# A change to a kernel

A Trainium2 kernel in raw Bass. Each change is traced through the code before it is run; then its result is given, and at the end why.

## The inputs

From the reference program:

~~~python
D_MODEL = 1024
BATCH = 1
SEQ = 2048
DEPTH = 1
DEC_BATCH = 8
DEC_SEQ = 1
PAST_LEN = 8192
PAGE_SIZE = 128
MIX_WIDTH = D_MODEL
ATT_WIDTH = MIX_WIDTH // 2
SSM_WIDTH = MIX_WIDTH - ATT_WIDTH
HEAD_DIM = 64
N_ATT_HEADS = ATT_WIDTH // HEAD_DIM
SSM_GROUP_CH = 16
N_SSM_GROUPS = SSM_WIDTH // SSM_GROUP_CH
SSM_STATE = 64
IN_WIDTH = 3 * ATT_WIDTH + SSM_WIDTH
D_FF = 2816
CONV_W = 3
Q_BLOCK = 128
RMS_EPS = 1e-6
DT_MIN = 1e-3
DT_MAX = 1e-1
SB_BIAS_INIT = -6.0
kernel_name = "hymba_stickbreak_s5_convffn_step"
~~~

The reference program's inputs, by name, type and shape:

~~~text
x_prompt: float32 [1, 2048, 1024]
x_sample: float32 [8, 1, 1024]
cache_k: float32 [1, 640, 128, 8, 64]
cache_v: float32 [1, 640, 128, 8, 64]
state_ssm_re: float32 [1, 8, 32, 64]
state_ssm_im: float32 [1, 8, 32, 64]
state_ffn_conv: float32 [1, 8, 2, 2816]
page_table: int32 [8, 64]
g_pre_mix: float32 [1, 1024]
w_in: float32 [1, 1024, 2048]
sb_bias: float32 [1, 8]
g_att_out: float32 [1, 512]
lam_re: float32 [1, 32, 64]
lam_im: float32 [1, 32, 64]
log_dt: float32 [1, 32]
b_re: float32 [1, 32, 64, 16]
b_im: float32 [1, 32, 64, 16]
c_re: float32 [1, 32, 16, 64]
c_im: float32 [1, 32, 16, 64]
d_skip: float32 [1, 32, 16]
w_glu: float32 [1, 512, 512]
g_ssm_out: float32 [1, 512]
w_out: float32 [1, 1024, 1024]
g_post_mix: float32 [1, 1024]
g_pre_ffn: float32 [1, 1024]
w_gate: float32 [1, 1024, 2816]
w_up: float32 [1, 1024, 2816]
conv_w: float32 [1, 3, 2816]
conv_b: float32 [1, 2816]
w_down: float32 [1, 2816, 1024]
g_post_ffn: float32 [1, 1024]
~~~

## The kernel

This version passes the check below. Parts that the changes do not touch are left out, as marked.

~~~python
import math
from contextlib import ExitStack
import concourse.bass as bass
from concourse import mybir
F32 = mybir.dt.float32
F32R = mybir.dt.float32r
I32 = mybir.dt.int32
ALU = mybir.AluOpType
ACT = mybir.ActivationFunctionType
AX = mybir.AxisListType
P = 128
D = 1024
KD = D // P
T = 2048
NS = 8
NT = T + NS
H, HD = 8, 64
AW = H * HD
QT = AW // P
G, GC, NP = 32, 16, 64
PAIRS = G // 2
L = 8
NC = T // L
# ... lines 24 to 26 left out
NPG = 64
CH = 512
NCH = T // CH
# ... lines 30 to 39 left out
            self.nc.all_engine_barrier()
    def sb(self, name, shape, dt=F32):
        return self.ctx.enter_context(self.nc.sbuf_tensor(f"{self.name}_{name}", shape, dt))
    def far(self, name, shape, dt=F32):
        return self.ctx.enter_context(self.nc.sbuf_tensor(f"{self.name}_{name}", shape, dt, side="right"))
    def ps(self, name, shape):
        return self.ctx.enter_context(self.nc.psum_tensor(f"{self.name}_{name}", shape, F32))
    def sem(self, name):
        self.signals.append(self.nc.alloc_semaphore(name=f"{self.name}_{name}"))
        return self.signals[-1]
    def sems(self, name, n):
        return [self.sem(f"{name}{i}") for i in range(n)]
def rsqrt_mean(pool, own, count, out, mean, eps, mhalf):
    pool.tensor_tensor(out, mean, eps, ALU.add).then_inc(own, 1)
    pool.wait_ge(own, count + 1)
    return pool.tensor_tensor(out, out, mhalf, ALU.pow)
def stage_project(nc, A, keep, later):
    with ExitStack() as outer:
        mo = Stage(nc, outer, "project")
        xh, xl = mo.sb("xh", [P, KD, NT], F32R), mo.sb("xl", [P, KD, NT], F32R)
        project_qku(nc, A, keep, xh, xl)
        pre = ssm_tables(nc, later)
        project_v(nc, A, keep, xh, xl, pre)
    return pre
def project_qku(nc, A, keep, xh, xl):
# ... lines 65 to 74 stand in the diff
        xg = m.sb("xg", [P, 2, KD, P])
        w = {x: m.sb(f"w{x}", [P, KD, P]) for x in "qku"}
        wh, wl = ({x: m.sb(f"w{x}{part}", [P, KD, P], F32R) for x in "qku"} for part in ("h", "l"))
        qu_sb = m.sb("qu_sb", [P, NT])
        bank = m.ps("bank", [P, 8, CH])
        ident, mhalf, eps = keep["ident"], keep["mhalf"], keep["eps"]
        x_loaded = m.sems("x_loaded", XS)
        g_loaded = m.sem("g_loaded")
        squared, rms_steps, rms_ready = m.sem("squared"), m.sem("rms_steps"), m.sem("rms_ready")
        normed, turned, gained, x_hi, x_lo = (m.sem(n) for n in ("normed", "turned", "gained", "x_hi", "x_lo"))
        w_hi, w_lo = ({x: m.sem(f"w{x}_{part}") for x in "qku"} for part in ("hi", "lo"))
        w_loaded = {x: m.sem(f"w{x}_loaded") for x in "qku"}
        w_used = m.sem("w_used")
        chunk_ready, qk_evac, u_evac = m.sem("chunk_ready"), m.sem("qk_evac"), m.sem("u_evac")
        q_stored, k_stored, u_stored = m.sem("q_stored"), m.sem("k_stored"), m.sem("u_stored")
        k_turned, k_copied, ktok_stored = m.sem("k_turned"), m.sem("k_copied"), m.sem("ktok_stored")
        consts = m.sem("consts")
# ... lines 92 to 121 stand in the diff
                                 ktok).then_inc(ktok_stored, 16)
                    sp.dma_start(A["k_sample"][0, :, 0].rearrange("b h d -> b (h d)")[:, bass.ds(i * P, P)],
                                 kstok).then_inc(ktok_stored, 16)
                with sp.Fori(0, QT - 1) as i:
                    for n, x in enumerate("qku"):
                        sp.wait_ge(w_lo[x], i + 1)
                        sp.dma_start(w[x][:], w_in[:, :, bass.ds((i + 1) * P + w_col[x], P)]).then_inc(w_loaded[x], 16)
                    store_k(i)
                store_k(QT - 1)
                sp.wait_ge(ktok_stored, 32 * QT)
                for done in (q_stored, k_stored, u_stored):
                    sp.wait_ge(done, 16 * QT)
            @block.gpsimd
            def _(pool):
                pool.memset(ident[:], 0.0).then_inc(consts, 1)
                pool.memset(mhalf[:], -0.5).then_inc(consts, 1)
                pool.memset(eps[:], EPS).then_inc(consts, 1)
# ... lines 139 to 179 stand in the diff
                        o, n = chunk(tc)
# ... lines 181 to 195 stand in the diff
                    act.wait_ge(u_evac, (i + 1) * PER)
                    act.dma_start(A["uT"][bass.ds(i * P, P), :], qu_sb[:]).then_inc(u_stored, 16)
# ... lines 198 to 238 stand in the diff
                        split("q", i + 1)
                        split("k", i + 1)
                    dve.wait_ge(q_stored, i * 16 + 16)
                    for tc in range(PER):
                        o, n = chunk(tc)
                        dve.wait_ge(chunk_ready, i * 15 + 2 * PER + tc + 1)
                        if tc < NCH:
                            dve.tensor_copy(u3[:, :, tc * (CH // L):(tc + 1) * (CH // L)],
                                            bank[:, tc, :].rearrange("p (k t) -> p t k", t=L)).then_inc(u_evac, 1)
                        else:
                            dve.tensor_copy(qu_sb[:, o:o + n], bank[:, tc, 0:n]).then_inc(u_evac, 1)
                    dve.wait_ge(ktok_stored, i * 32)
                    for b in range(4):
                        dve.wait_ge(k_turned, i * 5 + b + 1)
                        dve.tensor_copy(ktok[:, 4 * b:4 * b + 4, :],
                                        bank[:, 5 + b % 2, :].rearrange("p (n c) -> p n c", c=P)).then_inc(k_copied, 1)
                    dve.wait_ge(k_turned, i * 5 + 5)
# ... lines 256 to 291 stand in the diff
                            if n == 0:
# ... lines 293 to 308 stand in the diff
    b_raw = m.far("b_raw", [P, 2, PAIRS, GC])
    cT = m.far("cT", [P, 2, PAIRS, GC])
    dT = m.far("dT", [GC, G])
    lam = m.far("lam", [P, 3, PAIRS])
    sm = m.far("sm", [P, 24, PAIRS])
    e_base = m.far("e_base", [P, PAIRS])
    ang = m.far("ang", [P, 4, PAIRS])
    cnt = m.far("cnt", [P, 4, PAIRS])
    sc = m.far("sc", [P, 4, PAIRS])
    rho8 = m.far("rho8", [P, PAIRS])
    pw = m.far("pw", [P, 2, L + 1, PAIRS])
    pwd = m.far("pwd", [P, 2, L + 1, PAIRS])
    bb = m.far("bb", [P, 2, PAIRS, GC])
    CL = m.far("CL", [P, 2, PAIRS, L + 1, GC])
    tmp = m.far("tmp", [P, 2, PAIRS // 2 * (L + 1) * GC])
    turn_by = m.far("turn_by", [P, 6, PAIRS])
    raw = bb[0:PAIRS].rearrange("p r a c -> p (r a c)").rearrange("p (n q) -> p n q", q=P)
    c_raw = tmp[:, 0, 0:2 * QT * P].rearrange("p (n j q) -> p n j q", n=2, j=QT)
    return dict(m=m, raw=raw, c_raw=c_raw, ldt=ldt, b_raw=b_raw, cT=cT, dT=dT, lam=lam, sm=sm, e_base=e_base, ang=ang, cnt=cnt, sc=sc, rho8=rho8, pw=pw, pwd=pwd, bb=bb, CL=CL, tmp=tmp, turn_by=turn_by)
def project_v(nc, A, keep, xh, xl, pre):
    with ExitStack() as ctx:
        m = Stage(nc, ctx, "v")
        WS, VS = KD, 4
        wvh, wvl = m.sb("wvh", [P, KD, AW], F32R), m.sb("wvl", [P, KD, AW], F32R)
        vtok = m.sb("vtok", [P, VS, AW])
        v_bank = m.ps("bank", [P, 4, AW])
        bank = m.ps("bank_pre", [P, 3, CH])
        ident = keep["ident"]
# ... lines 337 to 339 left out
        w_loaded, w_hi, w_lo = m.sems("w_loaded", KD), m.sem("w_hi"), m.sem("w_lo")
# ... lines 341 to 346 left out
        TILES = T // P + 1
        with nc.Block() as block:
            @block.sync
            def _(sp):
                def load_w(k):
                    if k >= WS:
                        sp.wait_ge(w_lo, k - WS + 1)
                    sp.dma_start(wv[:, k % WS, :], A["w_in"][0, k * P:(k + 1) * P, 2 * AW:3 * AW]).then_inc(w_loaded[k], 16)
                for k in range(WS):
                    load_w(k)
                for n, x in enumerate(("lam_re", "lam_im")):
                    sp.dma_start(raw[:, n, :], A[x][0].rearrange("(a t) p -> a (t p)", t=2)).then_inc(params, 16)
                sp.dma_start(ldt[:], A["log_dt"][0].rearrange("(a t) -> a t", t=2)).then_inc(params, 16)
                for k in range(WS, KD):
                    load_w(k)
                for n, x in enumerate(("c_re", "c_im")):
# ... lines 363 to 365 left out
                for n, x in enumerate(("b_re", "b_im")):
# ... lines 367 to 369 left out
                for t in range(TILES):
                    n = P if t < T // P else NS
                    sp.wait_ge(v_copied, t + 1)
                    dst = A["v_prompt"][0, 0].rearrange("(n p) h d -> n p (h d)", p=P)[t] if t < T // P else \
# ... lines 374 to 388 left out
            def _(act):
                for k in range(KD):
                    act.wait_ge(w_loaded[k], 16)
                    act.activation(wvh[:, k, :], wv[:, k % WS, :], ACT.Copy).then_inc(w_hi, 1)
                for t in range(TILES):
                    n = P if t < T // P else NS
# ... lines 395 to 397 left out
                    act.activation(vtok[0:n, t % VS, :], v_bank[0:n, t % 4, :], ACT.Copy).then_inc(v_copied, 1)
# ... lines 399 to 402 left out
            def _(dve):
                for k in range(KD):
                    dve.wait_ge(w_hi, k + 1)
                    dve.tensor_tensor(wvl[:, k, :], wv[:, k % WS, :], wvh[:, k, :].bitcast(F32), ALU.subtract).then_inc(w_lo, 1)
# ... lines 407 to 415 left out
                def cmul(out_re, out_im, a_re, a_im, b_re, b_im, t0, t1, t2, t3):
# ... lines 417 to 420 left out
                    free(tt(out_re, t0, t1, ALU.subtract))
                    chain(tt(out_im, t2, t3, ALU.add))
                dve.wait_ge(params, 48)
                dve.tensor_copy(raw[:, 2, :].rearrange("a (t p) -> a t p", t=2), ldt[:, :, None].to_broadcast([PAIRS, 2, NP])
# ... lines 425 to 431 left out
                dve.nop().then_inc(a_ready, 1)
                chain(ts(sm[:, 16, :], sm[:, 2, :], float(L), None, ALU.mult))
                dve.nop().then_inc(a8_ready, 1)
                chain(tt(ang[:, 0, :], lim, dt, ALU.mult))
                chain(ts(ang[:, 1, :], ang[:, 0, :], float(L), None, ALU.mult))
                def reduce_angle(x, n):
                    chain(ts(n, x, 1 / (2 * math.pi), ROUND, ALU.mult, ALU.add))
                    chain(ts(n, n, -ROUND, None, ALU.add))
                    for part in TWO_PI:
                        chain(stt(x, n, -part, x, ALU.mult, ALU.add))
# ... lines 442 to 445 left out
                dve.nop().then_inc(ang_ready, 1)
                for n in range(2):
                    dve.wait_ge(c_turned, n + 1)
                    for half in range(2):
                        rows = slice(half * NP, half * NP + NP)
                        src = bank[rows, 1 + n, :].rearrange("p (a t c) -> p a t c", t=2, c=GC)[:, :, half, :]
                        free(dve.tensor_copy(cT[rows, n], src))
# ... lines 453 to 461 left out
                for a, n in ((1, 1), (2, 2), (4, 4)):
                    by = [pw[:, r, a, :][:, None, :].to_broadcast([P, n, PAIRS]) for r in range(2)]
# ... lines 464 to 478 left out
                chain(tt(s(13), s(10), s(11), ALU.subtract))
# ... lines 480 to 483 left out
                wide = lambda x: x[:, :, None].to_broadcast([P, PAIRS, GC])
                cmul(bb[:, 0], bb[:, 1], b_raw[:, 0], b_raw[:, 1], wide(s(14)), wide(s(15)), *small)
                def over_steps(out, x, y, px, py, n, op, negate):
                    half = PAIRS // 2
                    by_t = lambda z: z[:, :, None, :].to_broadcast([P, half, n, GC])
                    by_c = lambda z: z.rearrange("p t a -> p a t")[:, :, :, None].to_broadcast([P, half, n, GC])
# ... lines 490 to 493 left out
                    if negate:
                        chain(stt(out, tmp[:, 0, 0:size], -1.0, tmp[:, 1, 0:size], ALU.mult, ALU.subtract))
# ... lines 496 to 498 left out
                for z in range(2):
                    pa = slice(z * (PAIRS // 2), (z + 1) * (PAIRS // 2))
                    flat = lambda r: CL[:, r, pa].rearrange("p a t c -> p (a t c)")
                    powers = [pw[:, r, :, pa] for r in range(2)]
                    over_steps(flat(0), cT[:, 0, pa], cT[:, 1, pa], powers[0], powers[1], n, ALU.subtract, False)
                    over_steps(flat(1), cT[:, 0, pa], cT[:, 1, pa], powers[1], powers[0], n, ALU.add, True)
                dve.nop().then_inc(cl_ready, 1)
                dve.wait_ge(dve_steps, done[0])
            @block.tensor
            def _(pe):
                for t in range(TILES):
                    n = P if t < T // P else NS
                    if t >= 4:
                        pe.wait_ge(v_copied, t - 3)
                    for k in range(KD):
                        if t == 0:
                            pe.wait_ge(w_lo, k + 1)
                        for z, (x, w) in enumerate(((xh, wvh), (xh, wvl), (xl, wvh))):
# ... lines 517 to 519 left out
                    if t == 0:
                        pe.wait_ge(ldt_wide, 1)
                        for n in range(3):
                            last = pe.transpose(bank[:, 0, n * PAIRS:(n + 1) * PAIRS], raw[:, n, :], ident[0:PAIRS, 0:PAIRS])
                        last.then_inc(lam_turned, 1)
                    if t == 1:
                        pe.wait_ge(bc_loaded, 16 * 7)
                        for n in range(2):
                            for j in range(QT):
                                last = pe.transpose(bank[:, 1 + n, j * P:(j + 1) * P], c_raw[:, n, j, :], ident[:])
# ... lines 530 to 535 left out
def stage_ssm(nc, A, keep, pre):
    with ExitStack() as ctx:
        m = Stage(nc, ctx, "ssm")
        ident = keep["ident"]
# ... lines 540 to 560 left out
        bank = m.ps("bank2", [P, 8, CH])
# ... lines 562 to 571 left out
        hs_done, fin_turned, fin_copied, stored = (m.sem(n) for n in ("hs_done", "fin_turned", "fin_copied", "ssm_stored"))
        with nc.Block() as block:
            @block.sync
            def _(sp):
                for n, x in enumerate(("state_ssm_re", "state_ssm_im")):
# ... lines 577 to 581 left out
                sp.dma_start(U_all[(L - 1) * GC:L * GC, :, NC:NC + NS], uT[:, :, T:NT]).then_inc(u_loaded, 16)
                sp.dma_start(U_all[0:GC, :, NC + NS:UC], uT[:, :, T:NT]).then_inc(u_loaded, 16)
# ... lines 584 to 588 left out
                for q in range(QT):
                    sp.wait_ge(z_ready, 8 * (q + 1))
                    gs = slice(8 * q, 8 * q + 8)
                    for t in range(L):
                        sp.dma_start(zT[:, gs, t * NC:(t + 1) * NC], ZS[t * GC:(t + 1) * GC, gs, 0:NC]).then_inc(stored, 16)
                    sp.dma_start(zT[:, gs, T:NT], ZS[0:GC, gs, Y_S:UC]).then_inc(stored, 16)
                sp.wait_ge(fin_copied, 10)
                for n, x in enumerate(("ssm_re_prompt", "ssm_im_prompt")):
                    sp.dma_start(A[x][0, 0].rearrange("(a t) p -> a (t p)", t=2), fin_p[:, n, :]).then_inc(stored, 16)
                for n, x in enumerate(("ssm_re_sample", "ssm_im_sample")):
                    sp.dma_start(A[x][0].rearrange("b g p -> b (g p)"), fin_s[:, n, :]).then_inc(stored, 16)
                sp.wait_ge(stored, 16 * (QT * (L + 1) + 4))
            @block.gpsimd
            def _(pool):
# ... lines 603 to 638 left out
                pool.nop().then_inc(pool_phase, 1)
# ... lines 640 to 643 left out
                for a in range(PAIRS):
# ... lines 645 to 651 left out
                    tt(Hs[:, 0, a, 1:NC + 1], r_(4), r_(5), ALU.subtract).then_inc(spun, 1)
                    pool.wait_ge(spun, 3 * a + 3)
                    pool.nop().then_inc(h_ready, 1)
            @block.scalar
            def _(act):
                for j in range(8):
                    act.wait_ge(w_ready, j + 1)
                    act.activation(W[:, 8 * (j // 2) + j % 2:8 * (j // 2) + 8:2, :], bank[0:GC, j % 2, :].rearrange("p (g q) -> p g q", g=4),
                                   ACT.Copy).then_inc(w_copied, 1)
                for n in range(8):
                    act.wait_ge(bl_turned, n + 1)
                    act.activation(BLT[:, n // 4, 4 * (n % 4):4 * (n % 4) + 4, :],
                                   bank[:, 2 + n % 2, :].rearrange("p (a q) -> p a q", a=4), ACT.Copy).then_inc(bl_copied, 1)
# ... lines 665 to 668 left out
            def _(dve):
# ... lines 670 to 700 left out
                dve.nop().then_inc(bl_ready, 1)
# ... lines 702 to 728 left out
                for a in range(PAIRS):
# ... lines 730 to 743 left out
                    tt(r_(2), r_(2), r_(3), ALU.subtract).then_inc(scan_steps, 1)
# ... lines 745 to 762 left out
                dve.nop().then_inc(hs_done, 1)
# ... lines 764 to 839 left out
PP = 2
# ... lines 841 to 847 left out
def stage_attention(nc, A, keep):
# ... lines 849 to 852 left out
    def cols(u):
# ... lines 854 to 859 left out
    with ExitStack() as ctx:
        m = Stage(nc, ctx, "att")
        ident = keep["ident"]
# ... lines 863 to 870 left out
        S = m.sb("S", [P, 2, CH])
# ... lines 872 to 892 left out
        bank = m.ps("bank3", [P, 8, CH])
# ... lines 894 to 896 left out
        loaded, consts, wide_set = m.sem("loaded3"), m.sem("consts3"), m.sem("wide_set")
# ... lines 898 to 936 left out
        with nc.Block() as block:
            @block.sync
            def _(sp):
                sp.dma_start(table_in, A["page_table"][:, :].rearrange("(o b) r -> o b r", o=1)).then_inc(table_loaded, 16)
                sp.dma_start(bias_all[:], A["sb_bias"].to_broadcast([P, H])).then_inc(loaded, 16)
                sp.dma_start(qsT[:, :, 0:NS], A["qT"].rearrange("(j p) n -> p j n", p=P)[:, :, T:NT]).then_inc(loaded, 16)
# ... lines 943 to 945 left out
                def load_qk(b, c):
                    i = NCH - 1 - c
                    if not (isinstance(b, int) and b == 0):
                        sp.wait_ge(qk_lo, (b - 1) * 2 * NCH + 2 * (i + 1))
                        sp.nop().then_inc(waited, 1)
# ... lines 951 to 954 left out
                def load_v_head(b, c):
                    if not (isinstance(b, int) and b == 0):
                        sp.wait_ge(av_done, (b - 1) * NU + LAST[c] + 1)
                        sp.nop().then_inc(waited, 1)
                    v = A["v_prompt"][0, 0].rearrange("(n p) h d -> p n (h d)", p=P)
                    sp.dma_start(vh[:, 4 * c:4 * c + 4, :], v[:, 4 * c:4 * c + 4, bass.ds(b * HD, HD)]).then_inc(v_piece[c], 16)
                def load_pages(which, ring, sem, row, n, free):
                    low = NPG - (n + 1) * PP
# ... lines 963 to 968 left out
                    for k, page in enumerate(pages):
                        sp.dma_start(ring[:, k, :], cache[which][bass.ds(page, 1)].rearrange("o s c -> s (o c)")).then_inc(sem, 16)
# ... lines 971 to 980 left out
                def round_(b, first, last):
                    tables = [(row, b)] + [(row_last, b - 1)] * (not first) + [(row_next, b + 1)] * (not last)
                    for place, seq in tables:
                        sp.dma_start(place[:], table[:, bass.ds(seq, 1), :].rearrange("o b r -> o (b r)")).then_inc(row_loaded, 16)
                    sp.wait_ge(row_loaded, 48 if first else b * 48 + (32 if last else 48))
                    sp.nop().then_inc(waited, 1)
# ... lines 987 to 1010 left out
                sp.dma_start(A["attT"].rearrange("(j p) n -> p j n", p=P)[:, :, T:NT], att_s[:]).then_inc(att_stored, 16)
# ... lines 1012 to 1015 left out
            def _(pool):
                pool.memset(negtri[:], -1.0).then_inc(consts, 1)
                pool.memset(negones[:], -1.0).then_inc(consts, 1)
                pool.memset(zero[:], 0.0).then_inc(consts, 1)
                pool.memset(fillm[:], 0.0).then_inc(consts, 1)
                pool.memset(one[:], 1.0).then_inc(consts, 1)
                pool.memset(R[:], 0.0).then_inc(consts, 1)
                pool.memset(qsT[:, :, NS:], 0.0).then_inc(q_padded, 1)
                pool.wait_ge(consts, 6)
                pool.memset(wide[:], 1.0).then_inc(wide_set, 1)
                pool.wait_ge(wide_set, 1)
                pool.memset(kh1[HD:P, :].bitcast(F32), 1.0).then_inc(wide_set, 1)
                pool.wait_ge(wide_set, 2)
                sel = pool.affine_select
                sel(out=negtri[:], in_=negtri[:], compare_op=ALU.is_ge, fill=0.0, base=0, pattern=[[-1, P]],
                    channel_multiplier=1).then_inc(consts, 1)
                sel(out=fillm[:], in_=fillm[:], compare_op=ALU.is_gt, fill=MASKED, base=0, pattern=[[1, P]],
                    channel_multiplier=-1).then_inc(consts, 1)
                pool.wait_ge(consts, 8)
# ... lines 1035 to 1051 left out
            def _(act):
# ... lines 1053 to 1055 left out
                act.activation(bias_part[:, 0, :], bias_all[:], ACT.Copy).then_inc(bias_rounded, 1)
                for n in range(1, BP):
                    act.wait_ge(bias_cut, n)
                    act.activation(bias_part[:, n, :], bias_left[:], ACT.Copy).then_inc(bias_rounded, 1)
                def split(b, c):
                    i = NCH - 1 - c
                    cs = slice(c * CH, (c + 1) * CH)
                    act.wait_ge(qk_loaded[i], 64 * (b + 1))
                    if not (isinstance(b, int) and b == 0):
                        act.wait_ge(z_ready, (b - 1) * NU + LAST[c] + 1)
                    act.activation(qhh[:, cs], qf[:, i, :], ACT.Copy).then_inc(qk_hi, 1)
                    act.activation(khl[:, cs], kf[:, i, :], ACT.Copy).then_inc(qk_hi, 1)
                    act.activation(kh1[0:HD, cs], kf[0:HD, i, :], ACT.Copy).then_inc(qk_hi, 1)
                    if c == NCH - 1:
                        act.wait_ge(wide_set, 2)
                        act.wait_ge(bias_now_ready, b + 1)
                    act.activation(qlb[HD:P, cs], wide[HD:P, :], ACT.Copy, scale=bias_now[HD:P, :]).then_inc(b_filled, 1)
                def copy_queries(b):
                    act.wait_ge(q_turned, b + 1)
                    act.wait_ge(k_used, b * NKK)
                    act.activation(q_wide[:], bank[:, S_B, :], ACT.Copy).then_inc(q_copied, 1)
# ... lines 1077 to 1079 left out
                def round_(b, steps, first, last, rest):
                    for s in steps:
# ... lines 1082 to 1084 left out
                        if not rest:
# ... lines 1086 to 1090 left out
                            act.activation(x, bank[:, s % NZ, cols(s):], ACT.Exp).then_inc(e_ready, 1)
# ... lines 1092 to 1094 left out
                        if u is not None:
# ... lines 1096 to 1098 left out
                            act.activation(Wt[:, u % NW, cols(u):], bank[:, u % NZ, cols(u):], ACT.Exp).then_inc(w_ready, 1)
                        r, u = behind(b, s, LAG + 2, first, rest)
                        if u is not None and U[u][1] == 0:
# ... lines 1102 to 1105 left out
                            act.activation(o_odd[:], bank[HD:P, O_B + c % 2, :], ACT.Copy).then_inc(odd_copied, 1)
# ... lines 1107 to 1126 left out
            def _(dve):
# ... lines 1128 to 1131 left out
                dve.wait_ge(consts, 8)
                for g in range(VG):
                    rows = slice(g * QUAD, (g + 1) * QUAD)
                    dve.tensor_copy(heads[rows, :].rearrange("p (h d) -> p h d", h=H),
                                    ident[rows, g * QUAD:g * QUAD + H][:, :, None].to_broadcast([QUAD, H, HD])).then_inc(heads_set, 1)
                for n in range(BP - 1):
                    dve.wait_ge(bias_rounded, n + 1)
                    tt(bias_left[:], (bias_left if n else bias_all)[:], bias_part[:, n, :].bitcast(F32), ALU.subtract).then_inc(bias_cut, 1)
# ... lines 1140 to 1155 left out
                def spread_queries(b):
                    dve.wait_ge(q_turned, b)
                    dve.tensor_copy(qrep[:], qsT[:, :, bass.ds(b, 1)].to_broadcast([P, QT, P])).then_inc(q_spread, 1)
# ... lines 1159 to 1162 left out
                def split(b, c):
                    i = NCH - 1 - c
                    cs, low = slice(c * CH, (c + 1) * CH), slice(HD, P)
                    dve.wait_ge(qk_hi, b * 3 * NCH + 3 * i + 3)
                    tt(qlb[0:HD, cs], qf[0:HD, i, :], qhh[0:HD, cs].bitcast(F32), ALU.subtract).then_inc(qk_lo, 1)
                    tt(khl[low, cs], kf[low, i, :], khl[low, cs].bitcast(F32), ALU.subtract).then_inc(qk_lo, 1)
# ... lines 1169 to 1339 left out
def stage_mix(nc, A, keep):
    with ExitStack() as outer:
        mo = Stage(nc, outer, "mix")
        ident, mhalf, eps = keep["ident"], keep["mhalf"], keep["eps"]
        bank = mo.ps("bank", [P, 8, CH])
        woh, wol = mo.sb("woh", [P, KD, D], F32R), mo.sb("wol", [P, KD, D], F32R)
        gm = mo.sb("gm", [P, KD])
        with ExitStack() as ctx:
# ... lines 1348 to 1359 left out
            def chunk(tc):
                return (tc * CH, CH) if tc < NCH else (T, NS)
# ... lines 1362 to 1456 left out
        with ExitStack() as ctx:
# ... lines 1458 to 1464 left out
            junk = m.sb("junk", [P, D])
            xn = m.sb("xn", [P, D])
            xt = m.sb("xt", [P, 2, KD, P])
            one = m.sb("one", [P, 1])
            st = m.sb("st", [P, 2, 8])
            g_loaded, mix_loaded, x_loaded = m.sem("g_loaded"), m.sems("mix_loaded", 2), m.sems("x_loaded", 2)
            squared, sums_ready, sums_copied = m.sem("squared"), m.sem("sums_ready"), m.sem("sums_copied")
# ... lines 1472 to 1475 left out
            x1_ready, x1_squared, xn_ready, turned = m.sem("x1_ready"), m.sem("x1_squared"), m.sem("xn_ready"), m.sem("turned")
# ... lines 1477 to 1493 left out
            with nc.Block() as block:
# ... lines 1495 to 1534 left out
                def _(pool):
                    pool.memset(one[:], 1.0).then_inc(one_set, 1)
                    def norm(t, s, ready, summed, out, mean, width, done):
                        n = rows(t)
                        v = st[0:n, s]
                        pool.wait_ge(ready, t + 1)
                        pool.tensor_tensor(v[:, out:out + width], v[:, mean:mean + width],
                                           eps[0:n, :].to_broadcast([n, width]), ALU.add).then_inc(summed, 1)
                        pool.wait_ge(summed, t + 1)
                        pool.tensor_tensor(v[:, out:out + width], v[:, out:out + width],
                                           mhalf[0:n, :].to_broadcast([n, width]), ALU.pow).then_inc(done, 1)
# ... lines 1546 to 1586 left out
                def _(dve):
# ... lines 1588 to 1599 left out
                    def gain(t, s):
                        n = rows(t)
                        dve.wait_ge(turned, t + 1)
                        if at_least(t, 2):
                            dve.wait_ge(xt_stored[s], 8 * (t - s))
                        tt(xt[:, s, :, 0:n], bank[:, 4:6, :].rearrange("p b (j t) -> p (b j) t", t=P)[:, :, 0:n],
                           gpre[:, :, None].to_broadcast([P, KD, n]), ALU.mult).then_inc(xt_ready, 1)
# ... lines 1607 to 1634 left out
                def _(pe):
# ... lines 1636 to 1644 left out
                    def turn(t):
                        n = rows(t)
                        pe.wait_ge(xn_ready, t + 1)
                        if at_least(t, 1):
                            pe.wait_ge(xt_ready, t)
                        for j in range(KD):
                            last = pe.transpose(bank[:, 4 + j // 4, (j % 4) * P:(j % 4) * P + n], xn[0:n, j * P:(j + 1) * P],
                                                ident[0:n, 0:n])
                        last.then_inc(turned, 1)
# ... lines 1654 to 1673 left out
def stage_ffn(nc, A, keep):
    with ExitStack() as ctx:
        m = Stage(nc, ctx, "ffn")
        ident, mhalf, eps = keep["ident"], keep["mhalf"], keep["eps"]
# ... lines 1678 to 1688 left out
        xh, xl = m.sb("xh", [P, KD, CH], F32R), m.sb("xl", [P, KD, CH], F32R)
# ... lines 1690 to 1705 left out
        bank = m.ps("bank", [P, 8, CH])
# ... lines 1707 to 1720 left out
        x_loaded, w_loaded, wd_loaded = m.sems("x_loaded", 4), m.sems("w_loaded", 2), m.sems("wd_loaded", 2)
        x_hi, x_lo, w_hi, w_lo = m.sem("x_hi"), m.sem("x_lo"), m.sems("w_hi", 2), m.sems("w_lo", 2)
# ... lines 1723 to 1732 left out
        down_ready, squared, mean_ready, r_ready = (m.sem(n) for n in ("down_ready", "squared", "mean_ready", "r_ready"))
# ... lines 1734 to 1758 left out
        with nc.Block() as block:
            @block.sync
            def _(sp):
# ... lines 1762 to 1786 left out
                def load_x(b, k):
                    if isinstance(b, int) and b == 0:
                        if k >= 4:
                            sp.wait_ge(x_lo, k - 3)
                        slot = k % 4
                    else:
                        sp.wait_ge(x_lo, b * KD + max(k - 1, 0))
                        sp.nop().then_inc(waited, 1)
                        if k < 2:
                            sp.wait_ge(squared, (b - 1) * TB)
                            sp.nop().then_inc(waited, 1)
                        slot = k % 2
                    sp.dma_start(x_slot[slot], A["xnT"][k * P:(k + 1) * P, bass.ds(b * CH, CH)]).then_inc(x_loaded[slot], 16)
# ... lines 1800 to 1870 left out
            def _(pool):
# ... lines 1872 to 1878 left out
                def norm(b, t):
                    v = st[:, t]
                    pool.wait_ge(squared, b * TB + t + 1)
                    pool.wait_ge(scaled[t], b)
                    pool.tensor_tensor(v[:, 1:2], v[:, 0:1], eps[:], ALU.add).then_inc(mean_ready, 1)
                    pool.wait_ge(mean_ready, b * TB + t + 1)
                    pool.tensor_tensor(v[:, 1:2], v[:, 1:2], mhalf[:], ALU.pow).then_inc(r_ready, 1)
# ... lines 1886 to 1902 left out
            def _(pe):
# ... lines 1904 to 1907 left out
                def one_block(b, last):
# ... lines 1909 to 1922 left out
                    def sample_channels(f):
# ... lines 1924 to 1932 left out
                        for j in range(2) if f == 0 else (None,):
                            cols = slice(0, 2 * P) if j is None else slice(j * P, (j + 1) * P)
# ... lines 1935 to 1985 left out
                    for f in range(FT):
# ... lines 1987 to 1992 left out
                        for t in order:
                            cols, sl = slice(t * P, (t + 1) * P), f % 2
# ... lines 1995 to 2019 left out
            def _(act):
                for r, x in ((0, A["state_ffn_conv"][0].rearrange("b w f -> (b w) f")), (TAP, A["conv_w"][0]), (BIAS, A["conv_b"])):
                    act.dma_start(rows[r:r + x.shape[0], :], x).then_inc(rows_loaded, 16)
                def split(j, n):
                    act.wait_ge(w_loaded[j], n * 16 + 16)
                    act.activation(wh[:, j], wf[:, j], ACT.Copy).then_inc(w_hi[j], 1)
# ... lines 2026 to 2107 left out
            def _(dve):
                ts, tt, stt = dve.tensor_scalar, dve.tensor_tensor, dve.scalar_tensor_tensor
                def split(j, n):
                    dve.wait_ge(w_hi[j], n + 1)
                    tt(wl[:, j], wf[:, j], wh[:, j].bitcast(F32), ALU.subtract).then_inc(w_lo[j], 1)
# ... lines 2113 to 2196 left out
                def scale(b, t):
# ... lines 2198 to 2219 left out
        A[name] = nc.dram_tensor(name + "_dram", shape, F32).ap()
    with ExitStack() as ctx:
        m = Stage(nc, ctx, "kept")
        keep = dict(ident=m.sb("ident", [P, P]), mhalf=m.sb("mhalf", [P, 1]), eps=m.sb("eps", [P, 1]))
# ... lines 2224 to 2243 left out
    arrays, A = {}, {}
# ... lines 2245 to 2247 left out
        A[name] = nc.dram_tensor(f"in_{name}_dram", a.shape, mybir.dt.from_np(a.dtype), kind="ExternalInput").ap()
    for name, shape in _OUTS:
        A[name] = nc.dram_tensor(f"out_{name}_dram", shape, F32, kind="ExternalOutput").ap()
# ... lines 2251 to 2253 left out
~~~

## The check

Each version is built for the chip and then run in the instruction-level simulator with its race detector on. The run must end, and the outputs must be finite and agree with the reference within bounds. A version can fail by a data race, a semaphore race, a deadlock, NaN or inf, wrong values, a read of memory that it has not written, or a refusal by the build. The simulator fills memory that was never written with NaN and refuses most reads of bytes that still belong to an earlier tile.

## Change 1, to the kernel above

~~~diff
--- before.py
+++ after.py
@@ -65,10 +65,11 @@
     with ExitStack() as ctx:
         m = Stage(nc, ctx, "qku")
         XS = 4
-        work = m.sb("work", [P, (XS + 1) * D])
-        xt, junk = work[:, 0:XS * D].rearrange("p (s d) -> p s d", s=XS), work[:, XS * D:]
-        ktok, k_sb = work[:, 0:T].rearrange("p (n c) -> p n c", c=P), work[:, T:T + NT]
-        kstok = work[0:NS, T + NT:T + NT + P]
+        work = m.sb("work", [P, XS * D])
+        xt = work[:].rearrange("p (s d) -> p s d", s=XS)
+        ktok, kstok = work[:, 0:T].rearrange("p (n c) -> p n c", c=P), work[0:NS, T:T + P]
+        k_sb = m.sb("k_sb", [P, NT])
+        junk = k_sb[:, 2 * CH:2 * CH + D]
         ss = m.sb("ss", [P, XS, 1])
         rms = m.sb("rms", [P, XS, 1])
         gT = m.sb("gT", [P, KD])
@@ -92,30 +93,37 @@
         w_in = A["w_in"][0].rearrange("(k p) c -> p k c", p=P)
         w_col = {"q": 0, "k": AW, "u": 3 * AW}
         x_p = A["x_prompt"][0].rearrange("(n p) d -> n p d", p=P)
-        NTILES = T // P + 1
-        ROUNDS = T // P // XS
+        LASTX = T // P
         PER = 5
+        K_BANK, T_BANK = 2, 4
+        HALF = KD // 2
+        def place(t):
+            return (t % XS, P, slice(t * P, (t + 1) * P)) if t < LASTX else (t % XS, NS, slice(T, NT))
+        def first_evac(x, r):
+            return (2 * r if r < NCH else 2 * NCH) + (1 if x == "q" else 2)
         def chunk(tc):
             return (tc * CH, CH) if tc < NCH else (T, NS)
         with nc.Block() as block:
             @block.sync
             def _(sp):
-                sp.dma_start(xt[0:NS, 0, :], A["x_sample"].rearrange("b o d -> (b o) d")).then_inc(x_loaded[0], 16)
+                def load_x(t):
+                    s, n, _ = place(t)
+                    if t >= XS:
+                        sp.wait_ge(turned, t - XS + 1)
+                    src = x_p[t] if t < LASTX else A["x_sample"].rearrange("b o d -> (b o) d")
+                    sp.dma_start(xt[0:n, s, :], src).then_inc(x_loaded[s], 16)
+                def load_w(x):
+                    sp.dma_start(w[x][:], w_in[:, :, w_col[x]:w_col[x] + P]).then_inc(w_loaded[x], 16)
+                load_x(0)
+                load_x(1)
                 with nc.allow_non_contiguous_dma(reason="a gain per partition"):
                     sp.dma_start(gT[:], A["g_pre_mix"].rearrange("o (k p) -> p (o k)", p=P)).then_inc(g_loaded, 16)
-                for n, x in enumerate("qku"):
-                    sp.dma_start(w[x][:], w_in[:, :, w_col[x]:w_col[x] + P]).then_inc(w_loaded[x], 16)
-                def load_x(i, s):
-                    sp.dma_start(xt[:, s, :], x_p[bass.ds(i * XS + s, 1)].rearrange("o p d -> p (o d)")
-                                 ).then_inc(x_loaded[s], 16)
-                for s in (1, 2, 3, 0):
-                    if s == 0:
-                        sp.wait_ge(turned, 1)
-                    load_x(0, s)
-                with sp.Fori(1, ROUNDS) as i:
-                    for s in range(XS):
-                        sp.wait_ge(turned, i * XS + s - 2)
-                        load_x(i, s)
+                load_x(2)
+                load_x(3)
+                for x in "qku":
+                    load_w(x)
+                for t in range(XS, LASTX + 1):
+                    load_x(t)
                 def store_k(i):
                     sp.wait_ge(k_copied, (i + 1) * 5)
                     sp.dma_start(A["k_prompt"][0, 0].rearrange("(n p) h d -> p n (h d)", p=P)[:, :, bass.ds(i * P, P)],
@@ -139,41 +147,56 @@
                 pool.wait_ge(consts, 3)
                 pool.affine_select(out=ident[:], in_=ident[:], compare_op=ALU.not_equal, fill=1.0, base=0,
                                    pattern=[[-1, P]], channel_multiplier=1).then_inc(consts, 1)
-                def rms_of(s, n, tile):
-                    pool.wait_ge(squared, tile + 1)
-                    rsqrt_mean(pool, rms_steps, tile, rms[0:n, s, :], ss[0:n, s, :], eps[0:n, :], mhalf[0:n, :]
+                for t in range(LASTX + 1):
+                    s, n, _ = place(t)
+                    pool.wait_ge(squared, t + 1)
+                    rsqrt_mean(pool, rms_steps, t, rms[0:n, s, :], ss[0:n, s, :], eps[0:n, :], mhalf[0:n, :]
                                ).then_inc(rms_ready, 1)
-                rms_of(0, NS, 0)
-                with pool.Fori(0, ROUNDS) as i:
-                    for s in range(XS):
-                        rms_of(s, P, i * XS + s + 1)
             @block.scalar
             def _(act):
-                def square(s, n, tile, loads):
-                    act.wait_ge(x_loaded[s], 16 * loads)
-                    act.wait_ge(squared, tile)
+                def square(t):
+                    s, n, _ = place(t)
+                    act.wait_ge(x_loaded[s], 16 * (t // XS + 1))
+                    act.wait_ge(squared, t)
                     act.activation(junk[0:n, :], xt[0:n, s, :], ACT.Square, scale=D ** -0.5,
                                    accum_out=ss[0:n, s, :]).then_inc(squared, 1)
-                def high(place, n, tile, cols):
-                    act.wait_ge(gained, tile + 1)
-                    act.activation(xh[:, :, cols], xg[:, place, :, 0:n], ACT.Copy).then_inc(x_hi, 1)
+                def high(t):
+                    _, n, cols = place(t)
+                    act.wait_ge(gained, t + 1)
+                    act.activation(xh[:, :, cols], xg[:, t % 2, :, 0:n], ACT.Copy).then_inc(x_hi, 1)
                 def split(x, i):
                     act.wait_ge(w_loaded[x], i * 16 + 16)
                     act.activation(wh[x][:], w[x][:], ACT.Copy).then_inc(w_hi[x], 1)
-                square(0, NS, 0, 1)
-                high(1, NS, 0, slice(T, NT))
-                for x in "qku":
-                    split(x, 0)
-                act.wait_ge(rms_ready, 1)
-                with act.Fori(0, ROUNDS) as i:
-                    for s in range(XS):
-                        if s == 0:
-                            act.wait_ge(rms_ready, i * XS + 1)
-                        square(s, P, i * XS + s + 1, i + 2 if s == 0 else i + 1)
-                    for s in range(XS):
-                        act.wait_ge(gained, i * XS + s + 2)
-                        act.wait_ge(consts, 4)
-                        act.activation(xh[:, :, bass.ds((i * XS + s) * P, P)], xg[:, s % 2], ACT.Copy).then_inc(x_hi, 1)
+                def first_copy(x, r):
+                    o, n = chunk(r)
+                    first = r % 2 if r < NCH else T_BANK
+                    act.wait_ge(chunk_ready, first_evac(x, r))
+                    if x == "q":
+                        act.activation(qu_sb[:, o:o + n], bank[:, first, 0:n], ACT.Copy, scale=HD ** -0.5).then_inc(qk_evac, 1)
+                    else:
+                        if r == 2:
+                            act.wait_ge(squared, LASTX + 1)
+                        second = K_BANK + first if r < NCH else T_BANK + 1
+                        act.activation(k_sb[:, o:o + n], bank[:, second, 0:n], ACT.Copy).then_inc(qk_evac, 1)
+                act.wait_ge(consts, 4)
+                for t in range(3):
+                    square(t)
+                for t in range(LASTX + 1):
+                    if t + 3 <= LASTX:
+                        square(t + 3)
+                    high(t)
+                    if t < 3:
+                        split("qku"[t], 0)
+                    r, s = t // XS, t % XS
+                    if s == 3 and r >= 1:
+                        first_copy("q", r - 1)
+                    if s == 1 and r >= 2:
+                        first_copy("k", r - 2)
+                first_copy("k", 2)
+                first_copy("q", 3)
+                first_copy("k", 3)
+                first_copy("q", NCH)
+                first_copy("k", NCH)
                 def out_copy(x, sb, i, first, stored, dram, scale):
                     act.wait_ge(stored, i * 16)
                     for tc in range(PER):
@@ -181,15 +204,24 @@
                         act.wait_ge(chunk_ready, i * 15 + first + tc + 1)
                         act.activation(sb[:, o:o + n], bank[:, tc, 0:n], ACT.Copy, scale=scale).then_inc(qk_evac, 1)
                     act.wait_ge(qk_evac, i * 10 + first + PER)
+                    store(sb, i, stored, dram)
+                def store(sb, i, stored, dram):
                     act.dma_start(dram[bass.ds(i * P, P), :], sb[:, :]).then_inc(stored, 16)
-                def column_tile(i, last):
+                def column_tile(i, last, copied):
                     act.wait_ge(u_stored, i * 16)
-                    out_copy("q", qu_sb, i, 0, q_stored, A["qT"], HD ** -0.5)
+                    if copied:
+                        act.wait_ge(qk_evac, 2 * PER)
+                        store(qu_sb, i, q_stored, A["qT"])
+                    else:
+                        out_copy("q", qu_sb, i, 0, q_stored, A["qT"], HD ** -0.5)
                     if not last:
                         act.wait_ge(w_used, i * 3 + 1)
                         split("q", i + 1)
                     act.wait_ge(k_turned, i * 5)
-                    out_copy("k", k_sb, i, PER, k_stored, A["kT"], 1.0)
+                    if copied:
+                        store(k_sb, i, k_stored, A["kT"])
+                    else:
+                        out_copy("k", k_sb, i, PER, k_stored, A["kT"], 1.0)
                     if not last:
                         act.wait_ge(w_used, i * 3 + 2)
                         split("k", i + 1)
@@ -198,41 +230,45 @@
                     if not last:
                         act.wait_ge(w_used, i * 3 + 3)
                         split("u", i + 1)
-                with act.Fori(0, QT - 1) as i:
-                    column_tile(i, False)
-                column_tile(QT - 1, True)
+                column_tile(0, False, True)
+                with act.Fori(1, QT - 1) as i:
+                    column_tile(i, False, False)
+                column_tile(QT - 1, True, False)
             @block.vector
             def _(dve):
-                def norm(s, n, tile):
-                    dve.wait_ge(rms_ready, tile + 1)
+                def norm(t):
+                    s, n, _ = place(t)
+                    dve.wait_ge(rms_ready, t + 1)
                     dve.tensor_scalar(xt[0:n, s, :], xt[0:n, s, :], rms[0:n, s, :], None, ALU.mult).then_inc(normed, 1)
-                def gain(s, n, tile, place):
-                    dve.wait_ge(turned, tile + 1)
-                    src = bank[:, 2 * s:2 * s + 2, :].rearrange("p b (j t) -> p (b j) t", t=P)[:, :, 0:n]
-                    dve.tensor_tensor(xg[:, place, :, 0:n], src, gT[:, :, None].to_broadcast([P, KD, n]), ALU.mult
+                def gain(t):
+                    _, n, _ = place(t)
+                    dve.wait_ge(turned, t + 1)
+                    if t >= 2:
+                        dve.wait_ge(x_lo, t - 1)
+                    b = T_BANK + 2 * (t % 2)
+                    src = bank[:, b:b + 2, :].rearrange("p b (j t) -> p (b j) t", t=P)[:, :, 0:n]
+                    dve.tensor_tensor(xg[:, t % 2, :, 0:n], src, gT[:, :, None].to_broadcast([P, KD, n]), ALU.mult
                                       ).then_inc(gained, 1)
-                def low(place, n, tile, cols):
-                    dve.wait_ge(x_hi, tile + 1)
-                    dve.tensor_tensor(xl[:, :, cols], xg[:, place, :, 0:n], xh[:, :, cols].bitcast(F32), ALU.subtract
+                def low(t):
+                    _, n, cols = place(t)
+                    dve.wait_ge(x_hi, t + 1)
+                    dve.tensor_tensor(xl[:, :, cols], xg[:, t % 2, :, 0:n], xh[:, :, cols].bitcast(F32), ALU.subtract
                                       ).then_inc(x_lo, 1)
                 def split(x, i):
                     dve.wait_ge(w_hi[x], i + 1)
                     dve.tensor_tensor(wl[x][:], w[x][:], wh[x][:].bitcast(F32), ALU.subtract).then_inc(w_lo[x], 1)
-                norm(0, NS, 0)
+                norm(0)
+                norm(1)
                 dve.wait_ge(g_loaded, 16)
-                gain(0, NS, 0, 1)
-                low(1, NS, 0, slice(T, NT))
-                for x in "qku":
-                    split(x, 0)
-                with dve.Fori(0, ROUNDS) as i:
-                    for s in range(XS):
-                        norm(s, P, i * XS + s + 1)
-                    for s in range(XS):
-                        dve.wait_ge(x_lo, i * XS + s)
-                        gain(s, P, i * XS + s + 1, s % 2)
-                        if s:
-                            low((s - 1) % 2, P, i * XS + s, bass.ds((i * XS + s - 1) * P, P))
-                    low(1, P, i * XS + XS, bass.ds((i * XS + XS - 1) * P, P))
+                for t in range(LASTX + 1):
+                    if t + 2 <= LASTX:
+                        norm(t + 2)
+                    gain(t)
+                    if t:
+                        low(t - 1)
+                    if 1 <= t <= 3:
+                        split("qku"[t - 1], 0)
+                low(LASTX)
                 u3 = qu_sb[:, 0:T].rearrange("p (t k) -> p t k", t=L)
                 def column_tile(i, last):
                     if not last:
@@ -256,36 +292,71 @@
                     dve.tensor_copy(kstok, bank[0:NS, 7, 0:P]).then_inc(k_copied, 1)
                     if not last:
                         split("u", i + 1)
-                with dve.Fori(0, QT - 1) as i:
+                column_tile(0, False)
+                with dve.Fori(1, QT - 1) as i:
                     column_tile(i, False)
                 column_tile(QT - 1, True)
             @block.tensor
             def _(pe):
                 pe.wait_ge(consts, 4)
-                def turn(s, n, tile):
-                    pe.wait_ge(normed, tile + 1)
+                def turn(t):
+                    s, n, _ = place(t)
+                    b = T_BANK + 2 * (t % 2)
+                    pe.wait_ge(normed, t + 1)
+                    if t >= 2:
+                        pe.wait_ge(gained, t - 1)
                     for j in range(KD):
-                        last = pe.transpose(bank[:, 2 * s + j // 4, (j % 4) * P:(j % 4) * P + n],
+                        last = pe.transpose(bank[:, b + j // 4, (j % 4) * P:(j % 4) * P + n],
                                             xt[0:n, s, j * P:(j + 1) * P], ident[0:n, 0:n])
                     last.then_inc(turned, 1)
-                turn(0, NS, 0)
-                pe.wait_ge(gained, 1)
-                for s in range(XS):
-                    turn(s, P, s + 1)
-                with pe.Fori(1, ROUNDS) as i:
-                    for s in range(XS):
-                        pe.wait_ge(gained, i * XS + s - 2)
-                        turn(s, P, i * XS + s + 1)
-                pe.wait_ge(x_lo, NTILES)
-                def product(x, tc, out):
+                def part(x, tc, out, ks):
                     o, n = chunk(tc)
-                    for k in range(KD):
+                    for k in ks:
                         for z, (a, t) in enumerate(((wh, xh), (wh, xl), (wl, xh))):
                             last = pe.matmul(out[:, 0:n], a[x][:, k, :], t[:, k, o:o + n],
                                              start=(k == 0 and z == 0), stop=(k == KD - 1 and z == 2))
-                    last.then_inc(chunk_ready, 1)
                     return last
-                with pe.Fori(0, QT) as i:
+                def product(x, tc, out):
+                    part(x, tc, out, range(KD)).then_inc(chunk_ready, 1)
+                def turn_keys(i):
+                    for b in range(4):
+                        pe.wait_ge(k_copied, i * 5 if b < 2 else i * 5 + b - 1)
+                        for j in range(4):
+                            last = pe.transpose(bank[:, 5 + b % 2, j * P:(j + 1) * P],
+                                                k_sb[:, (4 * b + j) * P:(4 * b + j + 1) * P], ident[:])
+                        last.then_inc(k_turned, 1)
+                    pe.transpose(bank[0:NS, 7, 0:P], k_sb[:, T:NT], ident[:]).then_inc(k_turned, 1)
+                for t in range(XS):
+                    turn(t)
+                for r in range(NCH):
+                    for s in range(XS):
+                        t = XS * (r + 1) + s
+                        if t <= LASTX:
+                            turn(t)
+                        x = "qk"[s // 2]
+                        first = r % 2 + (K_BANK if x == "k" else 0)
+                        if s % 2 == 0:
+                            pe.wait_ge(x_lo, XS * (r + 1))
+                            pe.wait_ge(w_lo[x], 1)
+                            if r >= 2:
+                                pe.wait_ge(qk_evac, first_evac(x, r - 2))
+                            part(x, r, bank[:, first, :], range(HALF))
+                        else:
+                            part(x, r, bank[:, first, :], range(HALF, KD)).then_inc(chunk_ready, 1)
+                pe.wait_ge(x_lo, LASTX + 1)
+                for n, x in enumerate("qk"):
+                    product(x, NCH, bank[:, T_BANK + n, :])
+                    pe.wait_ge(chunk_ready, 2 * NCH + n + 1)
+                    pe.nop().then_inc(w_used, 1)
+                pe.wait_ge(w_lo["u"], 1)
+                for tc in range(PER):
+                    pe.wait_ge(qk_evac, first_evac("q", NCH) if tc == NCH else first_evac("k", tc) if tc >= K_BANK else first_evac("q", tc + 2))
+                    product("u", tc, bank[:, tc, :])
+                pe.wait_ge(chunk_ready, 3 * PER)
+                pe.nop().then_inc(w_used, 1)
+                pe.wait_ge(qk_evac, 2 * PER)
+                turn_keys(0)
+                with pe.Fori(1, QT) as i:
                     for n, x in enumerate("qku"):
                         pe.wait_ge(w_lo[x], i + 1)
                         for tc in range(PER):
@@ -293,16 +364,10 @@
                                 pe.wait_ge(u_evac, i * PER)
                             else:
                                 pe.wait_ge(qk_evac, i * 10 + (n - 1) * PER + tc + 1)
-                            last = product(x, tc, bank[:, tc, :])
+                            product(x, tc, bank[:, tc, :])
                         pe.wait_ge(chunk_ready, i * 15 + (n + 1) * PER)
                         pe.nop().then_inc(w_used, 1)
-                    for b in range(4):
-                        pe.wait_ge(k_copied, i * 5 if b < 2 else i * 5 + b - 1)
-                        for j in range(4):
-                            last = pe.transpose(bank[:, 5 + b % 2, j * P:(j + 1) * P],
-                                                k_sb[:, (4 * b + j) * P:(4 * b + j + 1) * P], ident[:])
-                        last.then_inc(k_turned, 1)
-                    pe.transpose(bank[0:NS, 7, 0:P], k_sb[:, T:NT], ident[:]).then_inc(k_turned, 1)
+                    turn_keys(i)
 def ssm_tables(nc, ctx):
     m = Stage(nc, ctx, "pre")
     ldt = m.far("ldt", [PAIRS, 2])
~~~

### Trace

1. Hunks in order.
- Buffers: `work` shrinks from 5·D to 4·D. `k_sb` becomes its own [P, NT] tensor, `junk` aliases `k_sb[:, 1024:2048]`, and `ktok`/`kstok` alias `work`.
- Helpers: `place`, `first_evac`, `K_BANK` 2, `T_BANK` 4.
- SP: tiles 0..16 are loaded unrolled, with the sample tile last.
- Pool: the rms loop is unrolled.
- ACT: squares run three ahead, then `high`, the weight splits and `first_copy` of column tile 0. `column_tile(0, False, True)` stores q and k without copying them again.
- DVE: `norm` runs two ahead, and `gain` uses banks 4–7.
- PE: turns interleave with q/k half products in banks 0–3, then come sample products in banks 4 and 5, u in banks 0–4, `turn_keys(0)`, and the loop from 1.

2. Space. The growth is 1032 floats, or 4128 B. Sum: xh+xl 131584, work 16384, k_sb 8224, ss+rms 32, gT 32, xg 8192, w 12288, wh+wl 24576, qu_sb 8224, keep 520. Total 210056 B. The Trainium skill's SBUF page puts usable space at about 208 KiB per partition, which is 212992 B. About 2.9 KB remain, more than small padding would take. `ssm_tables` allocates only after `project_qku` returns.

3. Loads and slots. `load_x(t)` for t≥4 waits `turned >= t-3`, so tile t-4 has been turned. Tile 4 waits 1, tile 10 waits 7, tile 16 waits 13. ACT waits `16*(t//XS+1)`: tile 3 gives 16, tile 16 gives 80, and slot 0 has five loads (0, 4, 8, 12, 16). Can two loads of one slot be in flight on one semaphore? No: the turn of t-4 follows its norm, rms and square, which waited for its load. That chain also frees `ss[s]` and `rms[s]`.

4. Transpose banks. `b = T_BANK + 2*(t % 2)` gives 4,5 or 6,7. `turn(2)` waits `gained >= 1`, `turn(9)` waits 8, `turn(16)` waits 15, each covering gain t-2. `gain(t)` waits `turned >= t+1`.

5. `xg`. `gain(t)` waits `x_lo >= t-1`, so `low(t-2)` is done; that low waited on x_hi, so the high is done too. `low(t-1)` reads the other place, and its x_hi wait goes back through `gained`, which orders the DVE's own write of xg.

6. Can the start jam? ACT does squares 0,1,2, then square(3), high(0), split q. DVE does norm 0,1, then norm(2), gain(0); at t=1 norm(3), gain(1), low(0), split q. ACT's split q sits after high(0), which needs only gained 1. SP loads w before waiting on tile 4, and that wait needs only turned 1.

7. Can PE's x_lo wait jam? In round r PE waits `x_lo >= 4(r+1)` after `turn(4r+4)`. DVE reaches low(4r+3) after norm(4r+6) and gain(4r+4). The norm needs square(4r+6), issued in ACT trip 4r+3, whose load needs turned 4r+3, already reached. The gain needs turned 4r+5, given by the turn just issued. For r=3, low(15) needs gain(16) and `turn(16)`, which comes before the wait; norm(18) does not exist. No cycle found.

8. ACT copies inside that chain. Trip 7 copies q0 (`chunk_ready` 1), 9 k0 (2), 11 q1 (3), 13 k1 (4), 15 q2 (5); then k2 6, q3 7, k3 8, q4 9, k4 10. PE produces q0,k0,q1,k1,... in that order. For round 3's wait ACT must pass high(15), behind copies up to k1, whose chunk 4 was finished in round 1. q2's chunk 5 comes from round 2, so high(16) is not held either.

9. Product banks. q uses 0/1 and k uses 2/3. Round 2 q in bank 0 waits qk_evac 1 and k in bank 2 waits 2; round 3 waits 3 and 4. These counts match the copy order. Do transposes between halves spoil the open sum? The PSUM page confines a first matmul's clearing to its own 2 KiB bank, and the turns use 4–7. `start` is true only at k=0, z=0, so the second half accumulates.

10. Columns. Round r reads xh/xl columns 512r..512r+511, tiles 4r..4r+3, exactly what `x_lo` 4(r+1) covers. `w_lo[x] >= 1` is waited for each of q, k and u.

11. Sample products. `x_lo >= 17` implies gain(16), so banks 4,5 are free. q goes to bank 4 and k to bank 5; `first_copy` reads `first = T_BANK` and `second = T_BANK + 1`. The waits on 9 and 10 before the `w_used` nops match.

12. u in banks 0..4. The waits are tc0→5 (q2, bank 0), tc1→7 (q3, bank 1), tc2→6 (k2, bank 2), tc3→8 (k3, bank 3), tc4→9 (q4, bank 4). Each names the last reader. chunk_ready becomes 11..15, which is what DVE's `2*PER + tc + 1` expects.

13. `junk` against `k_sb`. k0 and k1 write columns 0..1023, outside junk. k2 starts at 1024, and `if r == 2` waits `squared >= 17`, all squares; k3 follows under the same observed value.

14. `turn_keys(0)` waits qk_evac 10, so k_sb is complete and bank 5 has been read. Banks 6,7 were last read by gain(15). `ktok` and `kstok` overwrite `work` only after DVE passed turned 17; squares precede norms and norms precede turns.

15. Column tile 0 hand-off. ACT waits qk_evac 10, stores qu_sb and k_sb, and splits q(1) on w_used 1 and k(1) on 2. SP reloads w on w_lo 1. DVE splits q, k, then waits q_stored 16 before writing u into qu_sb. No circular wait. The loop from 1 waits u_evac 5 before bank 0; ACT's q copies wait u_stored 16, and k copies wait k_turned 5 and k_stored 16. Counts 10 and 15 per tile hold, and stores still total 4 each.

16. Operands. Integer zero waits already occurred in `square(0, NS, 0, 1)`. `x_p[t]` gives [P, D], the sample source is [8, D] into `xt[0:8]`, and outputs are at most 512 fp32.

17. No fault was found. The riskiest new access is `first_copy("k", 2)` over the junk area, closed by `act.wait_ge(squared, LASTX + 1)`; next is the interleaved PE stream, closed by turning tile 4r+4 before each x_lo wait. What remains is the space margin of under 3 KB. The forecast is that it passes.

Verdict before the run: it passes the check (chance of passing: 90 in 100).

### Result

The version passed the check.

## Why change 1 passed

A near version failed with a data race:

~~~text
PsumBankConflict: PSUM bank conflict (core 0): PE WRITE(qku_bank) and the earlier Activation READ(qku_bank) both use PSUM bank 1, partitions 0-31, and nothing orders them: the earlier instruction is Activation instruction #44 and engine PE is only synchronized with Activation instructions through #42.
Prior Instruction I-314 : ACT Activation wait:S[qku_chunk_ready]>=7 out=[dt.float32@qku_qu_sb_set+1536:[[2056, 128], [1, 512]]] in=[dt.float32@qku_bank_set+512:[[4096, 128], [1, 512]], 0, 0.125, 0] func=ActivationFunctionType.Copy  update:S[qku_qk_evac]++1
[cut]
~~~

From that version to this one:

~~~diff
--- before.py
+++ after.py
@@ -351,5 +351,5 @@
                 pe.wait_ge(w_lo["u"], 1)
                 for tc in range(PER):
-                    pe.wait_ge(qk_evac, first_evac("k", tc) if tc < NCH else 2 * PER - 1)
+                    pe.wait_ge(qk_evac, first_evac("q", NCH) if tc == NCH else first_evac("k", tc) if tc >= K_BANK else first_evac("q", tc + 2))
                     product("u", tc, bank[:, tc, :])
                 pe.wait_ge(chunk_ready, 3 * PER)
~~~

The tightest place is the first u pass. It overwrites banks 0 to 3, which now hold q and k results of column tile 0, and ACT empties them in the order q2, k2, q3, k3. The last reader of bank 1 is therefore the q3 copy, the seventh `qk_evac` increment. For tc 1 the passing line waits `first_evac("q", tc + 2)`, which is 7.

The near version waited `first_evac("k", 1)`, which is 4. Its message names that pair: PE writes bank 1, and nothing orders it after the ACT copy after `qku_chunk_ready` >= 7, output at +1536, that reads it.

For tc 0 it waited 2 where q2 needs 5, yet no conflict on bank 0 is reported. The code supplies the order there. ACT issues the q2 copy before `high(16)`, and PE has waited `x_lo` 17. Counting 17 squares, 17 highs, 3 splits and 5 copies puts `high(16)` at ACT instruction 42, k2 at 43 and q3 at 44, which fits "only synchronized with Activation instructions through #42". For tc 2, 3 and 4 both versions wait 6, 8 and 9.

The rule, from the PSUM page and the message, is that two engines must be ordered on a bank and quadrant even when one only reads.

The trace in hindsight. The forecast was right. Step 12 decided it: the waits 5, 7, 6, 8, 9 each name the copy that last reads the bank, and the 7 for bank 1 is what the near version lacked. Recounted without change: 210056 B, the loads of slot 0, the copy order of step 8, and the waits of steps 9 and 13. The pass settles the space margin of step 2 (under 3 KB) for this build, and the cross-engine chain of steps 7 and 8 ends without deadlock. Behaviour on a chip was not run.

To carry over. When a first pass is unrolled and results get new PSUM banks, list for each bank that the next product overwrites its last reader in the reader's own issue order, and check that the wait reaches that count; the count of another bank's copy with the same loop index may be too small.
